# A change to a kernel

A Trainium2 kernel in raw Bass. Each change is traced through the code before it is run; then its result is given, and at the end why.

## The inputs

From the reference program:

~~~python
D_MODEL = 1024
BATCH = 1
SEQ = 256
DEPTH = 2
N_MIXERS = 2
CONV_WIDTH = 3
HEAD_DIM = 64
N_Q_HEADS = D_MODEL // HEAD_DIM
N_KV_HEADS = 4
GROUP = N_Q_HEADS // N_KV_HEADS
WINDOW = 128
BLOCK = 128
D_FF = ((8 * D_MODEL // 3 + 255) // 256) * 256
QKV_WIDTH = (N_Q_HEADS + 2 * N_KV_HEADS) * HEAD_DIM
N_CONV_LAYERS = (DEPTH + 1) // 2
N_ATTN_LAYERS = DEPTH // 2
EPS = 1e-6
DEPTH_2 = 1
N_HEADS = 8
HEAD_DIM_2 = D_MODEL // N_HEADS
ATTN_WIDTH = N_HEADS * HEAD_DIM_2
ROT_DIM = HEAD_DIM_2 // 4
ROPE_THETA = 500000.0
MOBA_BLOCK = 256
MOBA_TOPK = 3
Q_CHUNK = 32
LRU_WIDTH = D_MODEL
LRU_BLOCKS = 4
LRU_BLOCK_WIDTH = LRU_WIDTH // LRU_BLOCKS
CONV_WIDTH_2 = 4
LRU_C = 8.0
D_FF_2 = 4 * D_MODEL
NORM_EPS = 1e-6
MASK_VALUE = -1e30
SPLITS = (ATTN_WIDTH, 2 * ATTN_WIDTH, 3 * ATTN_WIDTH,
          3 * ATTN_WIDTH + LRU_WIDTH, 3 * ATTN_WIDTH + 2 * LRU_WIDTH,
          3 * ATTN_WIDTH + 2 * LRU_WIDTH + D_MODEL)
IN_COLS = 3 * ATTN_WIDTH + 2 * LRU_WIDTH + 2 * D_MODEL
def setup_inputs(seed=0):
    out = dict(first_inputs(seed))
    for name, value in second_inputs(seed + 1).items():
        if name != "x":
            out[name + "_2"] = value
    return out
def setup_inputs(seed=0):
    import zlib
    import numpy as np
    out = dict(_drawn_inputs(seed))
    spreads = {}
    factors = {'attn_q_gain': 5.0,
     'attn_k_gain': 4.958,
     'attn_sinks': 27.234,
     'conv_b_2': 3.382,
     'b_rg_a_2': 58.897,
     'b_rg_i_2': 33.669,
     'mlp_post_norm_2': 2.728}
    for name, (base, spread) in spreads.items():
        noise = np.random.default_rng([zlib.crc32(name.encode()), seed]).standard_normal(out[name].shape)
        drawn = base * np.exp(spread * noise) if base else spread * noise
        out[name] = jnp.asarray(drawn.astype(out[name].dtype))
    for name, factor in factors.items():
        out[name] = (out[name] * factor).astype(out[name].dtype)
    return out
~~~

## The kernel

This version passes the check below. Parts that the changes do not touch are left out, as marked.

~~~python
from contextlib import ExitStack
import concourse.bass as bass
from concourse import mybir
import numpy as np
F32 = mybir.dt.float32
F32R = mybir.dt.float32r
ACT = mybir.ActivationFunctionType
ALU = mybir.AluOpType
AX = mybir.AxisListType
P = 128
TOK = 256
D = 1024
KT = D // P
WARMING = 9
EPS = 1e-6
# ... lines 16 to 19 left out
FF2 = 4096
ROT = 32
ROWS = 48
PIECE = 8 * P
BIG = 1e30
BODIES = [("bx", 4), ("c", 2), ("o", 2), ("up0", 11), ("dn0", 6),
          ("qkv", 3), ("wo", 2), ("up1", 11), ("dn1", 6),
          ("x2", 2), ("q2", 2), ("k2", 2), ("rg", 1), ("v2", 2), ("g2", 2), ("ga", 2), ("gl", 2),
# ... lines 28 to 34 stand in the diff
    B0[_name], T0[_name] = _b, _t
# ... lines 36 to 47 stand in the diff
        if first <= n < first + 24:
            return GROUP_K[(n - first) // 2 % 3][1]
    return 8
def chunk_offset(c):
    short = 0
    for name in ("dn0", "dn1"):
        first = 2 * B0[name]
        short += sum(1 for j in range(4) if first + 3 * j + 2 < c)
    return c * 2 * P * PIECE - short * 2 * P * 2 * P
# ... lines 57 to 64 left out
VEC, NVEC = vec_columns()
CON = {"ones": 0, "half": 128, "ident": 256, "mask": 384, "cos": 768, "sin": 1024}
NCON = 1280
PAIRS1 = HEADS1 // 2
def head1(i):
    tile, half = divmod(i, 2)
    return 4 * (2 * (tile // 4) + half) + tile % 4
def build(nc, bias_in_dram, x_in, stream, vecs_in, sinks_in, cons_in, out):
    with ExitStack() as ctx:
        sb = lambda n, s, d=F32: ctx.enter_context(nc.sbuf_tensor(n, s, d))
        sem = lambda n: ctx.enter_context(nc.semaphore(n))
        raw = sb("raw", [P, 4, 2 * PIECE])
        whi = sb("whi", [P, 4, 8, P], F32R)
        wlo = sb("wlo", [P, 4, 8, P], F32R)
# ... lines 79 to 81 left out
        spill = sb("spill", [P, 4, TOK])
# ... lines 83 to 88 left out
        rbc = sb("rbc", [P, TOK])
# ... lines 90 to 94 left out
        lamb = sb("lamb", [P, 6, KT])
        lam8 = sb("lam8", [P, KT])
        nlam8 = sb("nlam8", [P, KT])
        rtmp = sb("rtmp", [ROWS, 2, TOK])
        rcos = sb("rcos", [P, TOK])
        rsin = sb("rsin", [ROWS, TOK])
        upsq = sb("upsq", [P, 4, TOK])
        scratch = sb("scratch", [P, 1])
        mx = sb("mx", [P, 2, 4])
        nmx = sb("nmx", [P, 2, 4])
        den = sb("den", [P, 2, 4])
        esink = sb("esink", [P, 2, 4])
# ... lines 107 to 113 stand in the diff
        cv = region0.enter_context(nc.sbuf_tensor("cv", [P, KT, TOK], F32))
        region0.close()
        region1 = ExitStack()
        sb1 = lambda n, s: region1.enter_context(nc.sbuf_tensor(n, s, F32))
        qkv = sb1("qkv", [P, 12, TOK])
        lnk = sb1("lnk", [P, 2, TOK])
        kinv = sb1("kinv", [P, 2, TOK])
# ... lines 121 to 127 left out
        bias = sb1("bias", [P, HEADS1, 3 * P])
# ... lines 129 to 146 left out
        bank = [ctx.enter_context(nc.psum_tensor(f"bank{i}", [P, 512], F32)) for i in range(8)]
        STAT, ATT, OUT = 4, 5, 7
        HSUM = 3 * P
        con = lambda name, n, rows=P: cons[0:rows, CON[name]:CON[name] + n]
        vec = lambda name, i: vecs[:, VEC[name] + i:VEC[name] + i + 1]
        small_in = sem("small_in")
        vecs_loaded = sem("vecs_loaded")
# ... lines 154 to 159 stand in the diff
        spilled = sem("spilled")
        pre_added = sem("pre_added")
        scaled = sem("scaled")
        hval_ready = sem("hval_ready")
        relu_ready = sem("relu_ready")
        emptied = sem("emptied")
        rg_emptied = sem("rg_emptied")
        split_hi = sem("split_hi")
        split_lo = sem("split_lo")
        resid = sem("resid")
        squared = sem("squared")
# ... lines 171 to 173 left out
        rbc_ready = sem("rbc_ready")
# ... lines 175 to 227 left out
        gelu_ready = sem("gelu_ready")
        lru_ready = sem("lru_ready")
        lru_hi = sem("lru_hi")
        lru_lo = sem("lru_lo")
        gates_ready = sem("gates_ready")
        merged = sem("merged")
        mrg_hi = sem("mrg_hi")
# ... lines 235 to 244 stand in the diff
        SCALED = {"bx": 0, "up0": 16, "up1": 38}
# ... lines 246 to 256 stand in the diff
            return bank[4 + 2 * (part % 2) + m // 2][:, m % 2 * TOK:(m % 2 + 1) * TOK]
        def q_bank(t):
            return bank[t if t < 4 else 2 + t % 2][:, 0:TOK]
        def conv_acc(t):
            return bank[ATT + t % 2][:, 0:TOK]
        def head_of(r):
            i, odd = divmod(r - HEAD_AT, 3)
            return i if not odd and 0 <= i < HEADS2 else None
        def repeat(eng, count, body):
            if count >= 3:
                with eng.Fori(0, count) as i:
                    body(i)
            else:
                for i in range(count):
                    body(i)
        block = ctx.enter_context(nc.Block())
        @block.sync
        def _(sp):
            sp.dma_start(vecs[:], vecs_in).then_inc(vecs_loaded, 16)
            sp.dma_start(x[:, 0:4, :], x_in[:, 0:4, :]).then_inc(x_loaded[0], 16)
            for p in range(4):
                at = chunk_offset(p // 2)
                src = stream[at:at + 2 * P * PIECE].rearrange("(p n) -> p n", p=P)
                half = slice(p % 2 * PIECE, (p % 2 + 1) * PIECE)
                sp.dma_start(raw[:, p // 2, half], src[:, half])\
                  .then_inc(first_raw[p // 2] if p % 2 == 0 else raw_loaded[p // 2], 16)
                if p == 1:
                    sp.dma_start(x[:, 4:8, :], x_in[:, 4:8, :]).then_inc(x_loaded[1], 16)
            def load(b, h, offset, size, waits):
                if waits:
                    if h == 1:
                        sp.wait_ge(lo_ready, 4 * b - 4)
                    sp.wait_ge(raw_loaded[h], 16 * b)
                    if h == 0:
                        sp.wait_ge(lo_ready, 4 * b - 6)
# ... lines 292 to 297 stand in the diff
                        load(first + i, h, chunk_offset(2 * first) + (2 * i + h) * 2 * P * PIECE, 2 * PIECE, True)
                repeat(sp, count, body)
            sp.dma_start(cons[:], cons_in).then_inc(small_in, 16)
            sp.dma_start(sinks[:], sinks_in).then_inc(small_in, 16)
            for h in range(2):
                sp.wait_ge(raw_loaded[h], 16)
                load(1, h, chunk_offset(2 + h), 2 * PIECE, False)
            loads(2, 5)
            sp.dma_start(bias[:].rearrange("p h k -> p (h k)"), bias_in_dram).then_inc(bias_in, 16)
            loads(7, B0["dn0"] - 7)
            for name, after in (("dn0", "qkv"), ("dn1", "x2")):
                for c in range(12):
# ... lines 310 to 323 stand in the diff
                narrow = dst[:, 0:TOK]
                for i0 in range(0, len(tiles), 2):
                    pair = [(i, tiles[i]) for i in range(i0, min(i0 + 2, len(tiles)))]
                    for i, k in pair:
                        if dst.shape[1] == 2 * TOK:
                            pe.matmul(dst, whi[:, slot, at + i, :], X[:, k, :, :], start=first and i == 0, stop=False)
                        else:
                            pe.matmul(narrow, whi[:, slot, at + i, :], X[:, k, 0, :], start=first and i == 0,
                                      stop=False)
                            pe.matmul(narrow, whi[:, slot, at + i, :], X[:, k, 1, :], start=False, stop=False)
                    for i, k in pair:
                        ins = pe.matmul(narrow, wlo[:, slot, at + i, :], X[:, k, 0, :],
                                        start=False, stop=last and i == len(tiles) - 1)
                return ins
            ring = bank[0:4]
            def acc(i, wide=False):
                return ring[i % 4][:, 0:2 * TOK if wide else TOK]
            def stat(norm):
                if norm == 0:
                    pe.wait_ge(small_in, 32)
                pe.wait_ge(sq_added, SQ0[norm + 1])
                ins = pe.matmul(bank[STAT][:, 0:TOK], con("ones", P), ssum[:], start=True, stop=norm not in LATE)
                if norm in LATE:
                    pe.wait_ge(squared, 8 * norm + 8)
                    ins = pe.matmul(bank[STAT][:, 0:TOK], con("ones", P), sq[:, 1, :], start=False, stop=True)
                ins.then_inc(stat_ready, 1)
# ... lines 350 to 355 stand in the diff
                    if step == "norm":
                        if norm is not None:
                            stat(norm)
                        continue
                    a, b, p = step
                    n, tile = 4 * B0[name] + p, T0[name] + p
                    if a == 0:
                        pe.wait_ge(lo_ready, n + 1)
                        if tile >= 4:
                            pe.wait_ge(emptied, tile - 3)
                    for k in range(a, b):
# ... lines 367 to 369 left out
                        ins = blocks(p, X, [k], acc(p, name in S0), k == 0, k == KT - 1, at=k)
                    if b == KT:
                        ins.then_inc(piece_done, 1)
# ... lines 373 to 377 left out
            def rest(name, X):
                count = dict(BODIES)[name] - 1
# ... lines 380 to 385 left out
            def gated_down(name, split_at):
                for q in range(24):
                    g, c, m = q // 6, q // 2 % 3, q % 2
                    k0, kts = GROUP_K[c]
# ... lines 390 to 415 left out
            def head_sums(t):
# ... lines 417 to 421 left out
                else:
# ... lines 423 to 425 left out
                    for tb in range(2):
                        at = HSUM + 2 * tb
                        ins = pe.matmul(bank[ATT][:, at:at + 2], sq[:, t % 2, tb * P:(tb + 1) * P],
                                        con("half", P)[:, 0:P:P // 2], start=True, stop=True)
                    ins.then_inc(head_stat, 1)
            def q_tile(t, half):
# ... lines 432 to 434 left out
                ins = blocks(t % 4, xa, range(4 * half, 4 * half + 4), q_bank(t), half == 0, half == 1, at=4 * half)
# ... lines 436 to 445 left out
            for f in range(2):
                for tb in range(2):
                    ins = pe.transpose(bank[OUT][:, (2 * tb + f) * P:(2 * tb + f + 1) * P],
# ... lines 449 to 451 left out
            def scores1(i):
# ... lines 453 to 455 left out
                for cols, q_cols, k_cols in ((slice(0, P), slice(0, P), slice(0, P)),
                                             (slice(P, 3 * P), slice(P, 2 * P), slice(0, 2 * P))):
                    for h in range(2):
                        rows = slice(64 * h, 64 * h + 64)
                        ins = pe.matmul(bank[h][:, cols], qkv[rows, 4 + i, q_cols],
                                        qkv[rows, i // 4, k_cols], start=True, stop=True)
                ins.then_inc(scores, 1)
            def turn1(i):
# ... lines 464 to 466 left out
                for h in range(2):
                    for j in range(3):
                        ins = pe.transpose(bank[ATT + h][:, j * P:(j + 1) * P], pr1[:, i % 2, h, j * P:(j + 1) * P],
                                           con("ident", P))
                ins.then_inc(pt_turned, 1)
            def values1(i):
# ... lines 473 to 475 left out
                for h in range(2):
# ... lines 477 to 482 left out
                    ins = pe.matmul(o[:, P:2 * P], v[1], pt[:, 2 * P:3 * P], start=False, stop=True)
# ... lines 484 to 518 left out
            def turn_v(t):
# ... lines 520 to 522 left out
                for tb in range(2):
                    ins = pe.transpose(bank[STAT][:, tb * P:(tb + 1) * P], vfm[:, t % 2, tb * P:(tb + 1) * P],
# ... lines 525 to 537 left out
            def turn2(i):
# ... lines 539 to 544 left out
                for j in range(3):
                    ins = pe.transpose(bank[STAT][:, j * P:(j + 1) * P], pr2[:, i % 2, j * P:(j + 1) * P],
# ... lines 547 to 569 left out
            for r in range(4, AT["ba"]):
                n = R0 + r
                pe.wait_ge(lo_ready, n + 1)
                if AT["rg"] <= r < AT["v2"]:
# ... lines 574 to 576 left out
                    if part == 0:
                        pe.wait_ge(rbc_ready, NORM["pre2"] + 1)
                        pe.wait_ge(taps, 3 * KT)
                    if part >= 2:
                        pe.wait_ge(rg_emptied, 4 * (part - 1))
                    for m in range(4):
                        t = 4 * (part % 2) + m
                        ins = blocks(r % 4, xb, [t // 2 * 2, t // 2 * 2 + 1], rg_acc(part, m), True, True, at=2 * m)
                    ins.then_inc(piece_done, 1)
                else:
                    tile = T0[segment_of(r)] + r - AT[segment_of(r)]
                    pe.wait_ge(emptied, tile - 3)
                    if AT["q2"] <= r - 4 < AT["rg"]:
                        pe.wait_ge(rot_out, r - 4 - AT["q2"] + 1)
                    elif AT["v2"] <= r < AT["v2"] + 4:
                        pe.wait_ge(rot_out, 12 + r - AT["v2"] + 1)
                    blocks(r % 4, xa, range(8), acc(r), True, True).then_inc(piece_done, 1)
                beside(r)
            first_body("ba", xb, None, att_lo, PAIRS1, IN_ORDER)
            rest("ba", xb)
            first_body("bl", xa, None, lru_lo, 0, STAIR)
# ... lines 598 to 619 stand in the diff
                if free:
                    if p % 2 == 0:
                        act.wait_ge(raw_loaded[p // 2], 16 * b + 16)
                    act.wait_ge(piece_done, 4 * b + p - 3)
                slot = (b % 2) * 2 + p // 2
# ... lines 625 to 632 stand in the diff
                act.wait_ge(piece_done, n + 1)
                act.activation(spill[:, slot, :], ring[slot][:, TOK:2 * TOK], ACT.Copy).then_inc(spilled, 1)
            def square(t, norm, src):
                if t >= 2:
                    act.wait_ge(sq_added, SQ0[norm] + max(1, t - 2))
                elif norm > 0 and t == 0:
                    act.wait_ge(sq_added, SQ0[norm])
                elif norm > 0:
                    act.wait_ge(stat_ready, norm)
                act.activation(sq[:, t % 2, :], src, ACT.Square).then_inc(squared, 1)
            def norm_tile(t, gain, norm):
                act.activation(xa[:, t, 0, :], x[:, t, :], ACT.Copy, scale=vec(gain, t)).then_inc(split_hi, 1)
                square(t, norm, x[:, t, :])
            LOGS = "natural_log_exp_and_others"
            def rms(norm):
                act.wait_ge(stat_ready, norm + 1)
                act.activation(lnms[:], bank[STAT][:, 0:TOK], ACT.Ln, scale=1.0 / D, bias=EPS).then_inc(ln_ready, 1)
                act.wait_ge(ln_ready, norm + 1)
                act.activation(rbc[:], lnms[:], ACT.Exp, scale=-0.5).then_inc(rbc_ready, 1)
# ... lines 652 to 686 left out
                spill_tile(4 * (B0["bx"] + i) + p, p)
# ... lines 688 to 749 left out
            def head_rstd(i):
                cols = slice(4 * i, 4 * i + 4)
# ... lines 752 to 812 left out
            def exps(i, sc, pr):
# ... lines 814 to 817 left out
                act.activation(pr[:, s, 0:P], sc[:, s, 0:P], ACT.Exp, bias=nmx[:, s, 0:1],
                               accum_out=den[:, s, 0:1])
                act.activation(pr[:, s, P:3 * P], sc[:, s, P:3 * P], ACT.Exp, bias=nmx[:, s, 1:2],
                               accum_out=den[:, s, 1:2]).then_inc(exped, 1)
# ... lines 822 to 830 left out
            def beside(r):
                if 0 <= r - CONV_AT < 16:
                    t = (r - CONV_AT) // 2
                    if r % 2 == 0:
# ... lines 835 to 838 left out
                        act.activation(conv_acc(t), xl[:, t, 0:TOK], ACT.Identity, scale=vec("conv2", t),
                                       bias=vec("convb2", t)).then_inc(tap0, 1)
# ... lines 841 to 875 left out
                if r - AT["v2"] in (16, 17):
                    half = slice(0, 6) if r == AT["v2"] + 16 else slice(6, KT)
# ... lines 878 to 893 left out
            for r in range(AT["ba"]):
                n = R0 + r
                if AT["rg"] <= r < AT["v2"]:
# ... lines 897 to 899 left out
                    for m in range(4):
                        t = 4 * (part % 2) + m
                        act.activation((rr if part < 2 else ga)[:, t, :], rg_acc(part, m), ACT.Sigmoid,
                                       bias=vec("ba" if part < 2 else "bi", t)).then_inc(rg_emptied, 1)
# ... lines 904 to 908 left out
            for t in range(8):
                next_weights(4 * B0["ba"] + t)
                for k in range(t - 1, t if t < 7 else 8):
                    if k >= 0:
                        act.wait_ge(lru_ready, k + 1)
                        act.activation(xa[:, k, 0, :], xc[:, k, :], ACT.Copy).then_inc(lru_hi, 1)
                if t == 1:
                    act.wait_ge(emptied, T0["gl"] + 8)
                    act.activation(gl[:], gl[:], ACT.Sigmoid).then_inc(gates_ready, 1)
            def merged_hi(t):
                act.wait_ge(merged, t + 1)
                act.activation(xb[:, t, 0, :], z[:, t % 4, :], ACT.Copy).then_inc(mrg_hi, 1)
            for t in range(8):
                next_weights(4 * B0["bl"] + t)
                if t >= 1:
                    merged_hi(t - 1)
            merged_hi(7)
            for t in range(8):
                n = 4 * B0["out2"] + t
                if t < 7:
                    next_weights(n)
# ... lines 930 to 935 stand in the diff
                if t == 7:
                    next_weights(n)
            for t in range(8):
                act.wait_ge(resid, t + 1)
                norm_tile(t, "mpre", NORM["mpre"])
            def up_hi(tile, slot):
                act.wait_ge(relu_ready, tile + 1)
                if not isinstance(tile, int) or tile >= 4:
# ... lines 944 to 974 stand in the diff
                dve.wait_ge(hi_ready, 4 * b + p + 1)
                if free:
                    dve.wait_ge(piece_done, 4 * b + p - 3)
                slot = (b % 2) * 2 + p // 2
                src = raw[:, slot, (p % 2) * kts * P:(p % 2 + 1) * kts * P]
# ... lines 980 to 987 stand in the diff
                return ring[i % 4][:, 0:TOK]
            def sum_tile(at, slot, dst):
                dve.wait_ge(spilled, at + 1)
                dve.tensor_tensor(dst, acc(slot), spill[:, slot, :], ALU.add).then_inc(emptied, 1)
            def scale_sum(tile, at, slot):
                dve.wait_ge(emptied, tile + 1)
                dve.tensor_tensor(z[:, slot, :], z[:, slot, :], rbc[:], ALU.mult).then_inc(scaled, 1)
            def scale_tile(n, slot, dst, by=None):
                dve.wait_ge(piece_done, n + 1)
                dve.tensor_tensor(dst, acc(slot), rbc[:] if by is None else by, ALU.mult).then_inc(emptied, 1)
            def rms(norm):
                dve.wait_ge(rbc_ready, norm + 1)
            def norm_lo(t, gain, split_at):
                dve.wait_ge(split_hi, split_at + t + 1)
                dve.scalar_tensor_tensor(out=xa[:, t, 1, :], in0=x[:, t, :], scalar=vec(gain, t),
                                         in1=xa[:, t, 0, :].bitcast(F32), op0=ALU.mult, op1=ALU.subtract)\
                   .then_inc(split_lo, 1)
# ... lines 1005 to 1007 left out
            dve.scalar_tensor_tensor(out=kgain[:], in0=vec("qg", 0), scalar=HD1 ** -0.5, in1=vec("kg", 0),
                                     op0=ALU.mult, op1=ALU.mult).then_inc(kgain_ready, 1)
# ... lines 1010 to 1053 left out
                sum_tile(S0["bx"] + 4 * i + p, p, z[:, p, :])
# ... lines 1055 to 1256 left out
            for r in range(AT["ba"]):
# ... lines 1258 to 1261 left out
                else:
# ... lines 1263 to 1267 left out
                    if name == "v2":
                        if t >= 2:
                            dve.wait_ge(v2_turned, t - 1)
                        dst = vfm[:, t % 2, :]
                    else:
                        dst = xl[:, t, 3:TOK + 3] if name == "x2" else DST[name][:, t, :]
# ... lines 1274 to 1300 left out
            for t in range(8):
                dve.wait_ge(piece_done, 4 * B0["out2"] + t + 1)
                dve.tensor_copy(mix[:, t, :], acc(t)).then_inc(emptied, 1)
                next_weights(4 * B0["out2"] + t)
            def post_scaled(src, gain, t, done, base):
                if t >= 2:
                    dve.wait_ge(done, base + t - 1)
                dve.scalar_tensor_tensor(out=z[:, t % 2, :], in0=src[:, t, :], scalar=vec(gain, t), in1=rbc[:],
                                         op0=ALU.mult, op1=ALU.mult).then_inc(post_step, 1)
            def post_add(t, at, done):
                dve.wait_ge(post_step, at + t + 1)
                dve.tensor_tensor(x[:, t, :], x[:, t, :], z[:, t % 2, :], ALU.add).then_inc(done, 1)
            dve.wait_ge(rbc_ready, NORM["post2"] + 1)
            post_scaled(mix, "post2", 0, resid, 0)
            for t in range(8):
                if t < 7:
                    post_scaled(mix, "post2", t + 1, resid, 0)
                post_add(t, 0, resid)
                if t >= 1:
# ... lines 1320 to 1355 stand in the diff
                if 1 <= t < (7 if norm in LATE else 8):
                    pool.wait_ge(squared, 8 * norm + t + 1)
                    if t == 1:
                        if norm > 0:
                            pool.wait_ge(stat_ready, norm)
                        pool.tensor_tensor(ssum[:], sq[:, 0, :], sq[:, 1, :], ALU.add).then_inc(sq_added, 1)
                    else:
                        pool.wait_ge(sq_added, SQ0[norm] + t - 1)
                        pool.tensor_tensor(ssum[:], ssum[:], sq[:, t % 2, :], ALU.add).then_inc(sq_added, 1)
            def add_squares(norm):
                for t in range(KT):
                    add_square(t, norm)
            def down(name, norm):
                for t in range(KT):
                    if t % 2 == 0:
                        for s in (t, t + 1):
                            pool.wait_ge(emptied, T0[name] + 2 * t + s - t + 1)
                            pool.tensor_tensor(x[:, s, :], x[:, s, :], z[:, s - t, :], ALU.add).then_inc(pre_added, 1)
# ... lines 1374 to 1409 left out
            for i in range(PAIRS1 + 1):
                if i < PAIRS1:
# ... lines 1412 to 1414 left out
                    for b in range(2):
                        cols, n = (slice(0, P), P) if b == 0 else (slice(P, 3 * P), 2 * P)
                        ins = pool.tensor_tensor(pr1[:, s, :, cols], pr1[:, s, :, cols],
# ... lines 1418 to 1441 left out
            def gated_input(t):
                pool.wait_ge(rg_emptied, 8 + t + 1)
                pool.tensor_tensor(xc[:, t, :], xc[:, t, :], ga[:, t, :], ALU.mult).then_inc(ix_ready, 1)
            for t in range(KT):
                gated_input(t)
            for k in range(KT):
                pool.wait_ge(mult_ready, 1 if k < 6 else 2)
                pool.wait_ge(ix_ready, k + 1)
                pool.tensor_tensor(xl[:, k, 0:TOK], xl[:, k, 0:TOK], xc[:, k, :], ALU.mult).then_inc(bx_ready, 1)
            pool.wait_ge(gelu_ready, 1)
            for k in range(KT):
                pool.wait_ge(scanned, k + 1)
                pool.tensor_tensor(xc[:, k, :], xc[:, k, :], g2[:, k, :], ALU.mult).then_inc(lru_ready, 1)
            for t in range(KT):
                pool.wait_ge(emptied, T0["bl"] + t + 1)
                pool.tensor_tensor(z[:, t % 4, :], z[:, t % 4, :], ga[:, t, :], ALU.add).then_inc(merged, 1)
            add_squares(NORM["post2"])
            add_squares(NORM["mpre"])
            def up_lo(i):
                for p in range(4):
                    pool.wait_ge(upsq_ready, 4 * i + p + 1)
                    pool.wait_ge(split_hi, SPLIT["hid2"] + 4 * i + p + 1)
# ... lines 1464 to 1476 stand in the diff
    part = w[rows][:, cols]
    return part.reshape(-1, P, 2, P).transpose(1, 2, 0, 3).reshape(-1)
def _stream(w):
    out = []
    def columns(m, cols, rows=slice(0, D)):
        out.append(_chunk(m, rows, cols))
    def cols(start):
# ... lines 1484 to 1533 left out
def _constants():
# ... lines 1535 to 1541 left out
    half = ROT // 2
# ... lines 1543 to 1545 left out
    for first, sign in ((0, -1.0), (32, 1.0)):
# ... lines 1547 to 1552 left out
    before = np.where(k > q, q + P - k, BIG)
# ... lines 1554 to 1589 left out
~~~

## The check

Each version is built for the chip and then run in the instruction-level simulator with its race detector on. The run must end, and the outputs must be finite and agree with the reference within bounds. A version can fail by a data race, a semaphore race, a deadlock, NaN or inf, wrong values, a read of memory that it has not written, or a refusal by the build. The simulator fills memory that was never written with NaN and refuses most reads of bytes that still belong to an earlier tile. The race detector takes semaphore waits and drains, with what follows from them, as order. Queue order serves between TensorE's matmuls and transposes, except in the row-tile case below; on another engine it does not order a compute instruction's write after an earlier compute instruction's read, whatever the distance. It also counts as data races, when nothing orders them, two engines on one PSUM bank and 32-partition quadrant, reads included; two matmuls from different row tiles of one tiling mode into one bank and quadrant; and two Pool instructions in which different Q7 cores both read or both write the same 16 partitions, the cores being counted from each operand's start partition. A wait on an engine's compute instruction covers its earlier compute instructions. Most reads of SBUF or PSUM bytes last written under another tensor's name are refused, padding included.

## Change 1, to the kernel above

~~~diff
--- before.py
+++ after.py
@@ -28,7 +28,7 @@
           ("ba", 2), ("bl", 2), ("out2", 2), ("mup", 8), ("mdn", 8)]
 TILES = {"bx": 16, "c": 8, "o": 8, "up0": 44, "dn0": 16, "qkv": 12, "wo": 8, "up1": 44, "dn1": 16,
          "x2": 8, "q2": 8, "k2": 8, "rg": 0, "v2": 8, "g2": 8, "ga": 8, "gl": 8,
-         "ba": 8, "bl": 8, "out2": 8, "mup": 32, "mdn": 16}
+         "ba": 8, "bl": 8, "out2": 8, "mup": 32, "mdn": 0}
 B0, T0 = {}, {}
 _b = _t = 0
 for _name, _n in BODIES:
@@ -36,12 +36,13 @@
     _b += _n
     _t += TILES[_name]
 ALL_BODIES = _b
+UNIT_BODIES = ("mdn",)
 GROUP_K = [(0, 8), (8, 8), (16, 6)]
 S0 = {}
 _s = 0
-for _name in ("bx", "up0", "dn0", "up1", "dn1", "mup", "mdn"):
+for _name in ("bx", "up0", "dn0", "up1", "dn1", "mup"):
     S0[_name] = _s
-    _s += KT if _name in ("dn0", "dn1", "mdn") else TILES[_name]
+    _s += KT if _name in ("dn0", "dn1") else TILES[_name]
 def blocks_of(n):
     for name in ("dn0", "dn1"):
         first = 4 * B0[name]
@@ -107,7 +108,13 @@
         rden = sb("rden", [P, 2, 4])
         region = ExitStack()
         hid = region.enter_context(nc.sbuf_tensor("hid", [P, 32, 2, TOK], F32R))
-        mres = region.enter_context(nc.sbuf_tensor("mres", [P, KT, TOK], F32))
+        mt = region.enter_context(nc.sbuf_tensor("mt", [P, 2, D], F32))
+        gb = region.enter_context(nc.sbuf_tensor("gb", [P, D], F32))
+        diag = region.enter_context(nc.sbuf_tensor("diag", [P, 2, P], F32))
+        msum = region.enter_context(nc.sbuf_tensor("msum", [P, 2, 2], F32))
+        mbase = region.enter_context(nc.sbuf_tensor("mbase", [P, 2], F32))
+        mln = region.enter_context(nc.sbuf_tensor("mln", [P, 2], F32))
+        minv = region.enter_context(nc.sbuf_tensor("minv", [P, 2], F32))
         region.close()
         region0 = ExitStack()
         u = region0.enter_context(nc.sbuf_tensor("u", [P, KT, TOK + 2], F32))
@@ -154,6 +161,7 @@
         x_loaded = [sem("x_loaded0"), sem("x_loaded1")]
         first_raw = [sem("first_raw0"), sem("first_raw1")]
         raw_loaded = [sem("raw_loaded0"), sem("raw_loaded1")]
+        unit_loaded = [sem("unit_loaded0"), sem("unit_loaded1")]
         hi_ready = sem("hi_ready")
         lo_ready = sem("lo_ready")
         piece_done = sem("piece_done")
@@ -235,10 +243,18 @@
         mrg_lo = sem("mrg_lo")
         post_step = sem("post_step")
         upsq_ready = sem("upsq_ready")
-        gained = sem("gained")
-        end_step = sem("end_step")
+        gain_rows = sem("gain_rows")
+        gb_ready = sem("gb_ready")
+        down_done = sem("down_done")
+        msummed = sem("msummed")
+        mbase_ready = sem("mbase_ready")
+        mt_ready = sem("mt_ready")
+        mln_ready = sem("mln_ready")
+        minv_ready = sem("minv_ready")
+        diag_ready = sem("diag_ready")
+        turned_out = sem("turned_out")
         final = sem("final")
-        final_pool = sem("final_pool")
+        final_act = sem("final_act")
         stored = sem("stored")
         SPLIT = {"mix0": 0, "cy": 8, "ffn0": 16, "hid0": 24, "mix1": 46, "ffn1": 54, "hid1": 62, "pre2": 84,
                  "mpre": 92, "hid2": 100}
@@ -246,11 +262,16 @@
         NORM = {"mix0": 0, "ffn0": 1, "mix1": 2, "ffn1": 3, "pre2": 4, "post2": 5, "mpre": 6, "mpost": 7}
         LATE = {NORM[name] for name in ("mix0", "post2", "mpre", "mpost")}
         SQ0 = [sum(6 if m in LATE else 7 for m in range(n)) for n in range(9)]
+        in_units = [b for name in UNIT_BODIES for b in range(B0[name], B0[name] + dict(BODIES)[name])]
+        def UNITS(b):
+            return b in in_units
         R0 = 4 * B0["x2"]
         AT = {name: 4 * B0[name] - R0 for name in ("x2", "q2", "k2", "rg", "v2", "g2", "ga", "gl", "ba")}
         CONV_AT = AT["q2"] - 4
         HEAD_AT = AT["v2"] + 5
         DST = {"x2": xl, "q2": q2, "k2": k2, "g2": g2, "ga": ga, "gl": gl}
+        def k_pairs(raw_slot, i):
+            return raw_slot.rearrange("p (m k c) -> p k m c", m=4, c=P)[:, 2 * i:2 * i + 2, :, :]
         def segment_of(r):
             return [name for name in AT if AT[name] <= r][-1]
         def rg_acc(part, m):
@@ -292,6 +313,15 @@
                     sp.wait_ge(x_loaded[1], 16)
                 src = stream[bass.ds(offset, P * size)].rearrange("(p n) -> p n", p=P)
                 sp.dma_start(raw[:, (b % 2) * 2 + h, 0:size], src).then_inc(raw_loaded[h], 16)
+            def load_half(b, h, chunks):
+                if h == 1:
+                    sp.wait_ge(lo_ready, 4 * b - 4)
+                sp.wait_ge(raw_loaded[h], 16 * b)
+                if h == 0:
+                    sp.wait_ge(lo_ready, 4 * b - 6)
+                dst = raw[:, (b % 2) * 2 + h, :].rearrange("p (g m k) -> p g m k", g=2, m=2)
+                for g, loaded in enumerate((raw_loaded, unit_loaded)):
+                    sp.dma_start(dst[:, g, :, :], chunks[:, g, :, h * 4 * P:(h + 1) * 4 * P]).then_inc(loaded[h], 16)
             def loads(first, count):
                 def body(i):
                     for h in range(2):
@@ -310,14 +340,18 @@
                     load(B0[name] + c // 2, c % 2, chunk_offset(2 * B0[name] + c), 2 * GROUP_K[c % 3][1] * P, True)
                 if after == "qkv":
                     loads(B0["qkv"], B0["dn1"] - B0["qkv"])
-            loads(B0["x2"], ALL_BODIES - B0["x2"])
-            for t in (0, 1, 6, 2, 3, 7, 4, 5):
-                if t < 6:
-                    sp.wait_ge(final, t + 1)
-                else:
-                    sp.wait_ge(final_pool, t - 5)
-                sp.dma_start(out[:, t, :], x[:, t, :]).then_inc(stored, 16)
-            sp.wait_ge(stored, 16 * KT)
+            loads(B0["x2"], B0["mdn"] - B0["x2"])
+            for j in range(8):
+                first = chunk_offset(2 * B0["mdn"] + 8 * (j % 2))
+                chunks = stream[first:first + 16 * P * PIECE].rearrange("(g c p m k) -> c p g m k", g=2, c=4, p=P, m=2)
+                for h in range(2):
+                    load_half(B0["mdn"] + j, h, chunks[j // 2])
+            for done, count, tiles, t in ((final, 1, slice(0, 4), 0), (final, 2, slice(4, 8), 0),
+                                          (final_act, 1, slice(0, 4), 1), (final_act, 2, slice(4, 6), 1),
+                                          (final, 3, slice(6, 8), 1)):
+                sp.wait_ge(done, count)
+                sp.dma_start(out[:, tiles, t * P:(t + 1) * P], x[:, tiles, t * P:(t + 1) * P]).then_inc(stored, 16)
+            sp.wait_ge(stored, 16 * 5)
         @block.tensor
         def _(pe):
             def blocks(slot, X, tiles, dst, first, last, at=0):
@@ -350,6 +384,14 @@
             def keep_warm(count):
                 for _ in range(count):
                     pe.matmul(bank[ATT][:, 0:TOK], con("ones", P), cons[:, 0:TOK], start=True, stop=True)
+            def unit(slot, X, k0, t, dst, first, last):
+                cols = slice(t * P, (t + 1) * P)
+                for k in range(2):
+                    hi, lo = [w[:, slot, 4 * k:4 * k + 4, :] for w in (whi, wlo)]
+                    pe.matmul(dst[:, :], X[:, k0 + k, 0, cols], hi, start=first and k == 0, stop=False)
+                    pe.matmul(dst[:, :], X[:, k0 + k, 0, cols], lo, start=False, stop=False)
+                    ins = pe.matmul(dst[:, :], X[:, k0 + k, 1, cols], hi, start=False, stop=last and k == 1)
+                return ins
             def first_body(name, X, norm, split, split_at, order):
                 seen = 0
                 for step in order:
@@ -598,22 +640,48 @@
             rest("bl", xa)
             first_body("out2", xb, None, mrg_lo, 0, STAIR)
             rest("out2", xb)
-            keep_warm(3)
+            def gain_row(half):
+                if half == 1:
+                    pe.wait_ge(gb_ready, 1)
+                for i in range(4):
+                    ins = pe.matmul(bank[OUT][:, i * P:(i + 1) * P], vec("mpost", 4 * half + i).to_broadcast([P, P]),
+                                    con("ident", P), start=True, stop=True)
+                ins.then_inc(gain_rows, 1)
+            gain_row(0)
             stat(NORM["post2"])
-            keep_warm(4)
+            gain_row(1)
+            keep_warm(2)
             first_body("mup", xa, NORM["mpre"], split_lo, SPLIT["mpre"], ONE_BY_ONE)
             rest("mup", xa)
-            for q in range(32):
-                g, c, m = q // 8, q // 2 % 4, q % 2
-                n, tile = 4 * B0["mdn"] + q, T0["mdn"] + 4 * g + m + (2 if c == 3 else 0)
-                pe.wait_ge(lo_ready, n + 1)
-                if q in (0, 6):
-                    pe.wait_ge(split_lo, SPLIT["hid2"] + (24 if q == 0 else 32))
-                if c in (0, 3):
-                    pe.wait_ge(emptied, tile - 3)
-                blocks(n % 4, hid, range(8 * c, 8 * c + 8), acc(tile, c < 3), c in (0, 3), c >= 2)\
-                    .then_inc(piece_done, 1)
-            stat(NORM["mpost"])
+            def turn_out(t):
+                where = [(bank[0], 0, 4), (bank[1], 4, 8)] if t == 0 else [(bank[2], 0, 4), (bank[3], 4, 6), (bank[4], 6, 8)]
+                if t == 1:
+                    for dst, f0, f1 in where:
+                        pe.matmul(dst[:, 0:(f1 - f0) * P], con("ident", P), x[:, f0:f1, P:2 * P], start=True, stop=False)
+                pe.wait_ge(mt_ready, 3 + t)
+                pe.wait_ge(diag_ready, t + 1)
+                for dst, f0, f1 in where:
+                    for f in range(f0, f1):
+                        ins = pe.matmul(dst[:, (f - f0) * P:(f - f0 + 1) * P], mt[:, t, f * P:(f + 1) * P],
+                                        diag[:, t, :], start=t == 0, stop=t == 0 or f == f1 - 1)
+                    ins.then_inc(turned_out, 1)
+            for j in range(8):
+                b, c, half = B0["mdn"] + j, j // 2, j % 2
+                for t in range(2) if j == 7 else [None]:
+                    for p in range(4):
+                        if t != 1:
+                            pe.wait_ge(lo_ready, 4 * b + p + 1)
+                            pe.wait_ge(split_lo, SPLIT["hid2"] + 8 * c + 2 * p + 2)
+                        if t == 1 and p == 3:
+                            turn_out(0)
+                        for tok in range(2) if t is None else [t]:
+                            ins = unit(p, hid, 8 * c + 2 * p, tok, bank[4 + 2 * half + tok], c == 0 and p == 0,
+                                       c == 3 and p == 3)
+                        if t is None:
+                            ins.then_inc(piece_done, 1)
+                    if t is not None:
+                        ins.then_inc(down_done, 1)
+            turn_out(1)
         @block.scalar
         def _(act):
             def round_weights(b, p, kts=8, free=True):
@@ -625,8 +693,18 @@
                 src = raw[:, slot, (p % 2) * kts * P:(p % 2 + 1) * kts * P]
                 act.activation(whi[:, p, 0:kts, :].rearrange("p k m -> p (k m)"), src, ACT.Copy)\
                    .then_inc(hi_ready, 1)
+            def round_unit(b, p):
+                if p % 2 == 0:
+                    act.wait_ge(raw_loaded[p // 2], 16 * b + 16)
+                    act.wait_ge(unit_loaded[p // 2], 16 * in_units.index(b) + 16)
+                act.wait_ge(piece_done, 4 * b + p - 3)
+                act.activation(whi[:, p, :, :].rearrange("p (k m) c -> p k m c", k=2),
+                               k_pairs(raw[:, (b % 2) * 2 + p // 2, :], p % 2), ACT.Copy).then_inc(hi_ready, 1)
             def next_weights(n):
-                if n + 4 < 4 * ALL_BODIES:
+                b = (n + 4) // 4
+                if UNITS(b):
+                    round_unit(b, n % 4)
+                elif n + 4 < 4 * ALL_BODIES:
                     round_weights((n + 4) // 4, n % 4, blocks_of(n + 4))
             ring = bank[0:4]
             def spill_tile(n, slot):
@@ -930,6 +1008,8 @@
                 act.wait_ge(emptied, T0["out2"] + t + 1)
                 square(t, NORM["post2"], mix[:, t, :])
                 if t == 7:
+                    act.wait_ge(gain_rows, 1)
+                    act.activation(gb[:, 0:512], bank[OUT][:, :], ACT.Copy).then_inc(gb_ready, 1)
                     rms(NORM["post2"])
                 if t == 5:
                     act.preload_act_table_set(LOGS)
@@ -944,31 +1024,44 @@
                     act.wait_ge(split_lo, SPLIT["hid2"] + tile - 3)
                 act.activation(upsq[:, slot, :], z[:, slot, :], ACT.Square).then_inc(upsq_ready, 1)
                 act.activation(hid[:, tile, 0, :], z[:, slot, :], ACT.Square).then_inc(split_hi, 1)
-            def squared_up(i):
+            def squared_up(i, weights):
+                first = isinstance(i, int) and i == 0
                 for p in range(4):
-                    if isinstance(i, int) and i == 0 and p == 0:
+                    if first and p == 0:
                         rms(NORM["mpre"])
                     spill_tile(4 * (B0["mup"] + i) + p, p)
-                    round_weights(B0["mup"] + i + 1, p)
-                    if p > 0 or not isinstance(i, int):
+                    weights(B0["mup"] + i + 1, p)
+                    if p > 0 or not first:
                         up_hi(4 * i + p - 1, (p - 1) % 4)
-            squared_up(0)
-            repeat(act, 7, lambda i: squared_up(i + 1))
+            squared_up(0, round_weights)
+            act.wait_ge(gain_rows, 2)
+            act.activation(gb[:, 512:], bank[OUT][:, :], ACT.Copy).then_inc(gb_ready, 1)
+            repeat(act, 6, lambda i: squared_up(i + 1, round_weights))
+            squared_up(7, round_unit)
             up_hi(31, 3)
-            for q in range(32):
-                n = 4 * B0["mdn"] + q
-                t = 2 * (q // 8) + q % 2
-                if q // 2 % 4 == 2:
-                    spill_tile(n, q % 2)
+            for n in range(4 * B0["mdn"], 4 * ALL_BODIES - 4):
                 next_weights(n)
-                if q // 2 % 4 == 3:
-                    act.wait_ge(emptied, T0["mdn"] + 4 * (q // 8) + q % 2 + 3)
-                    square(t, NORM["mpost"], mres[:, t, :])
-                    if t >= 6:
-                        act.wait_ge(squared, 8 * NORM["mpost"] + t + 1)
-                        act.activation(mres[:, t, :], mres[:, t, :], ACT.Copy, scale=vec("mpost", t))\
-                           .then_inc(gained, 1)
-            rms(NORM["mpost"])
+            def square_sum(half, t):
+                act.activation(spill[:, 2 * t:2 * t + 2, :].rearrange("p a b -> p (a b)"), bank[4 + 2 * half + t][:, :],
+                               ACT.Square, accum_out=msum[:, t, half:half + 1]).then_inc(msummed, 1)
+            act.wait_ge(piece_done, 4 * (ALL_BODIES - 1))
+            for t in range(2):
+                square_sum(0, t)
+            for t in range(2):
+                act.wait_ge(down_done, t + 1)
+                act.wait_ge(msummed, t + 1)
+                square_sum(1, t)
+                act.wait_ge(msummed, 3 + t)
+                act.wait_ge(mbase_ready, t + 1)
+                act.activation(mln[:, t:t + 1], msum[:, t, 1:2], ACT.Ln, scale=1.0 / D, bias=mbase[:, t:t + 1])\
+                   .then_inc(mln_ready, 1)
+                act.wait_ge(mln_ready, t + 1)
+                act.activation(minv[:, t:t + 1], mln[:, t:t + 1], ACT.Exp, scale=-0.5).then_inc(minv_ready, 1)
+            for i, (tiles, b) in enumerate(((slice(0, 4), bank[2]), (slice(4, 6), bank[3]))):
+                act.wait_ge(turned_out, 3 + i)
+                n = tiles.stop - tiles.start
+                act.activation(x[:, tiles, P:2 * P], b[:, 0:n * P].rearrange("p (a b) -> p a b", a=n), ACT.Copy)\
+                   .then_inc(final_act, 1)
         @block.vector
         def _(dve):
             def rest_weights(b, p, kts=8, free=True):
@@ -980,8 +1073,18 @@
                 dve.tensor_tensor(wlo[:, p, 0:kts, :].rearrange("p k m -> p (k m)"), src,
                                   whi[:, p, 0:kts, :].rearrange("p k m -> p (k m)").bitcast(F32), ALU.subtract)\
                    .then_inc(lo_ready, 1)
+            def rest_unit(b, p):
+                dve.wait_ge(hi_ready, 4 * b + p + 1)
+                dve.wait_ge(piece_done, 4 * b + p - 3)
+                dve.tensor_tensor(wlo[:, p, :, :].rearrange("p (k m) c -> p k m c", k=2),
+                                  k_pairs(raw[:, (b % 2) * 2 + p // 2, :], p % 2),
+                                  whi[:, p, :, :].rearrange("p (k m) c -> p k m c", k=2).bitcast(F32),
+                                  ALU.subtract).then_inc(lo_ready, 1)
             def next_weights(n):
-                if n + 4 < 4 * ALL_BODIES:
+                b = (n + 4) // 4
+                if UNITS(b):
+                    rest_unit(b, n % 4)
+                elif n + 4 < 4 * ALL_BODIES:
                     rest_weights((n + 4) // 4, n % 4, blocks_of(n + 4))
             ring = bank[0:4]
             def acc(i):
@@ -1320,36 +1423,48 @@
                     norm_lo(t - 1, "mpre", SPLIT["mpre"])
             dve.wait_ge(resid, 8)
             norm_lo(7, "mpre", SPLIT["mpre"])
-            def squared_up(i):
+            def squared_up(i, weights):
+                first = isinstance(i, int) and i == 0
                 for p in range(4):
-                    if isinstance(i, int) and i == 0 and p == 0:
+                    if first and p == 0:
                         rest_weights(B0["mup"] + 1, 0)
                         rms(NORM["mpre"])
-                    if not isinstance(i, int):
+                    if not first:
                         dve.wait_ge(split_hi, SPLIT["hid2"] + 4 * i + p - 3)
                     sum_tile(S0["mup"] + 4 * i + p, p, z[:, p, :])
                     dve.wait_ge(emptied, T0["mup"] + 4 * i + p + 1)
                     dve.scalar_tensor_tensor(out=z[:, p, :], in0=z[:, p, :], scalar=0.0, in1=rbc[:],
                                              op0=ALU.max, op1=ALU.mult).then_inc(relu_ready, 1)
-                    if not isinstance(i, int) or p > 0:
-                        rest_weights(B0["mup"] + i + 1, p)
-            squared_up(0)
-            repeat(dve, 7, lambda i: squared_up(i + 1))
-            for q in range(32):
-                t = 2 * (q // 8) + q % 2
-                if q // 2 % 4 == 2:
-                    sum_tile(S0["mdn"] + t, q % 2, mres[:, t, :])
-                if q // 2 % 4 == 3:
-                    dve.wait_ge(piece_done, 4 * B0["mdn"] + q + 1)
-                    dve.wait_ge(emptied, T0["mdn"] + 4 * (q // 8) + q % 2 + 1)
-                    dve.tensor_tensor(mres[:, t, :], acc(2 + q % 2), mres[:, t, :], ALU.add).then_inc(emptied, 1)
-                next_weights(4 * B0["mdn"] + q)
-            rms(NORM["mpost"])
-            post_scaled(mres, "mpost", 0, final, 0)
-            for t in range(6):
-                if t < 5:
-                    post_scaled(mres, "mpost", t + 1, final, 0)
-                post_add(t, 8, final)
+                    if not first or p > 0:
+                        weights(B0["mup"] + i + 1, p)
+            squared_up(0, rest_weights)
+            repeat(dve, 6, lambda i: squared_up(i + 1, rest_weights))
+            squared_up(7, rest_unit)
+            for n in range(4 * B0["mdn"], 4 * ALL_BODIES - 4):
+                next_weights(n)
+            def gained_half(half, t):
+                dve.wait_ge(msummed, 2 * half + t + 1)
+                dve.tensor_tensor(mt[:, t, half * 512:(half + 1) * 512], bank[4 + 2 * half + t][:, :],
+                                  gb[:, half * 512:(half + 1) * 512], ALU.mult).then_inc(mt_ready, 1)
+            dve.wait_ge(gb_ready, 2)
+            for t in range(2):
+                gained_half(0, t)
+                dve.tensor_scalar(mbase[:, t:t + 1], msum[:, t, 0:1], 1.0 / D, EPS, ALU.mult, ALU.add)\
+                   .then_inc(mbase_ready, 1)
+            for t in range(2):
+                gained_half(1, t)
+                dve.wait_ge(minv_ready, t + 1)
+                dve.tensor_scalar(diag[:, t, :], con("ident", P), minv[:, t:t + 1], None, ALU.mult)\
+                   .then_inc(diag_ready, 1)
+                if t == 0:
+                    for half in range(2):
+                        tiles = slice(4 * half, 4 * half + 4)
+                        dve.wait_ge(turned_out, half + 1)
+                        dve.tensor_tensor(x[:, tiles, 0:P], bank[half][:, :].rearrange("p (a b) -> p a b", a=4),
+                                          x[:, tiles, 0:P], ALU.add).then_inc(final, 1)
+            dve.wait_ge(turned_out, 5)
+            dve.tensor_copy(x[:, 6:8, P:2 * P], bank[4][:, 0:2 * P].rearrange("p (a b) -> p a b", a=2))\
+               .then_inc(final, 1)
         @block.gpsimd
         def _(pool):
             def add_square(t, norm):
@@ -1464,13 +1579,6 @@
                     pool.tensor_tensor(hid[:, 4 * i + p, 1, :], upsq[:, p, :], hid[:, 4 * i + p, 0, :].bitcast(F32),
                                        ALU.subtract).then_inc(split_lo, 1)
             repeat(pool, 8, up_lo)
-            add_squares(NORM["mpost"])
-            pool.wait_ge(rbc_ready, NORM["mpost"] + 1)
-            pool.wait_ge(gained, 2)
-            for t in (6, 7):
-                pool.tensor_tensor(mres[:, t, :], mres[:, t, :], rbc[:], ALU.mult).then_inc(end_step, 1)
-                pool.wait_ge(end_step, t - 5)
-                pool.tensor_tensor(x[:, t, :], x[:, t, :], mres[:, t, :], ALU.add).then_inc(final_pool, 1)
 def _tiles(v):
     return np.asarray(v).reshape(-1, P).T
 def _chunk(w, rows, cols):
~~~

### Trace

1. The diff, hunk by hunk.
 - `TILES["mdn"]` becomes 0, `UNIT_BODIES` is added, and `mdn` leaves `S0`.
 - `mres` gives way to `mt`, `gb`, `diag`, `msum`, `mbase`, `mln`, `minv`.
 - New semaphores include `unit_loaded[0..1]`, `gain_rows`, `gb_ready`, `down_done` and the end-chain ones. `gained`, `end_step`, `final_pool` go.
 - `in_units`, `UNITS` and `k_pairs` are added.
 - Sync: `load_half` makes two DMAs per raw half, `raw_loaded` for g=0 and `unit_loaded` for g=1. There are five stores.
 - TensorE: `unit` writes banks 4 to 7; `gain_row` writes bank 7; `turn_out` writes banks 0 to 4.
 - ScalarE: `round_unit`, the `gb` copies, `square_sum`, Ln/Exp and two output copies.
 - VectorE: `rest_unit`, `gained_half`, `mbase`, `diag` and the final adds.
 - Pool: the final norm work is removed.

2. Do the weight indices agree? For `j`, `first` starts at chunk `2*B0+8*(j%2)`, eight chunks as `(g c p m k)` with k=1024. `chunks[j//2]` takes K chunk c. `h*4*P` selects 512 columns, four K tiles. A raw half is then (g,m) x 512 = 2048 floats, the full slot. `k_pairs` reads `(m k c)` with m=4, c=128, hence k=4, and takes `2*i:2*i+2`. Piece p therefore holds K tiles `8c+2p` and `8c+2p+1`, which matches `unit(p, hid, 8 * c + 2 * p, ...)`. `_chunk` lays out `[p, m, ktile, c]`, so the values line up.

3. Are the `unit` operands legal? The stationary operand is `X[:, k0 + k, 0, cols]`, 128 columns; the moving operand is `[P,4,128]`, 512 columns; the output is one 2 KiB bank. The first matmul of each group has start at c=0, p=0, k=0, and each (half, tok) has its own bank. Interleaved groups do not share a zero region.

4. Piece counts. `next_weights` runs to `4*ALL_BODIES-5`, so body 7's four pieces are rounded, with `piece_done >= 4b+p-3` last asking for body 6's pieces. Body 7 increments `down_done` instead. `square_sum(0, .)` waits `4*(ALL_BODIES-1)`, covering j=6, the last half-0 body. The counts close.

5. Now the loads. Can both DMAs of a half, and those of the next body, be told apart? Quoted: for h=1 `lo_ready >= 4b-4`, then `sp.wait_ge(raw_loaded[h], 16 * b)`, then for h=0 `sp.wait_ge(lo_ready, 4 * b - 6)`, then two `dma_start`s, one incrementing `raw_loaded[h]` and one `unit_loaded[h]`. Let B = `B0["mdn"]`.
 - j=0, h=0: `raw_loaded[0] >= 16B`, `lo_ready >= 4B-6`; issues G0 (raw to 16B+16) and U0 (unit to 16).
 - j=1, h=0: b=B+1. It waits `raw_loaded[0] >= 16B+16`, which is G0 alone, and `lo_ready >= 4B-2`, which is pieces 0 and 1 of body B-1, the last `mup` body. It then issues G1 and U1.
 Nothing here says that U0 has landed.

6. Does `lo_ready` imply U0 indirectly? U0 is first waited for in `round_unit(B, 0)`: `act.wait_ge(unit_loaded[p // 2], 16 * in_units.index(b) + 16)`, value 16, in `squared_up(7, round_unit)`. Piece 0 of body B makes `lo_ready` 4B+1. The j=1 wait asks only 4B-2, reached during `squared_up(6)`, which prepares body B-1. So SP may issue U1 while U0 is in flight and before ScalarE's wait for 16. For h=1 the wait is `lo_ready >= 4B`, still without any piece of body B.

7. Could queue order rescue it? Both DMAs come from SP, but the Trainium skill's DMA page says completion is not FIFO per issuing engine, and that two DMAs in flight on one semaphore can fill each other's counts. U0's and U1's increments can jointly, or U1's alone, meet `unit_loaded[0] >= 16`. The original `load` avoids this by waiting `raw_loaded[h] >= 16*b` before each new increment; `load_half` carries that wait over for `raw_loaded` and has no counterpart for `unit_loaded`.

8. Middle trip j=4, h=0: `lo_ready >= 4(B+4)-6` covers two pieces of body B+2, whose unit half was waited for. U3 remains unconfirmed when U4 is issued, while ScalarE's wait for U3 is 64. The last trip j=7 has the same gap with U6. A premature pass would also let `round_unit` read `raw` columns 1024 to 2047 before they land.

9. `gb` is written at `out2`, t=7, earlier than `mres` ever was, at an offset beyond `hid`'s 64 KiB and `mt`'s 8 KiB. Whether live tensors overlap it depends on regions in left-out lines, so this stays undecided. Within the new names, `mt`, `gb`, `diag`, `mbase`, `mln`, `minv` and `msum` are each written before their printed reads.

10. `gain_row`: the broadcast column as stationary against `ident` gives gain[j] in every row. Half 1 waits `gb_ready >= 1` before rewriting bank 7; ScalarE copies half 1 after `gain_rows >= 2`. Later units on bank 7 wait `split_lo`, which follows that copy through `split_hi`.

11. Bank 4 in `turn_out(1)`: the identity matmul comes before `mt_ready >= 4`. Is it still being read? `turn_out(0)` already waited `mt_ready >= 3`, which includes `gained_half(0, 0)`, itself behind `msummed >= 1`. Both readers of bank 4 have finished.

12. End-chain deadlock? `mt_ready` 3 needs `msummed` 3, which needs `down_done` 1, issued before `turn_out(0)`. `diag_ready` 1 needs `minv_ready` 1, whose `mbase_ready` 1 came earlier. VectorE's `turned_out` 2 precedes its t=1 work, and TensorE reaches both parts of `turn_out(0)` without that work. No cycle appears.

13. Final values: t=0 adds x on VectorE; t=1 seeds x through `ident` with start, then accumulates without start. The stores wait `final` 1 to 3 and `final_act` 1 and 2, which match the increments. These places hold.

14. Weighing: arithmetic, banks and end chain close; the hidden region layout is the one open item. The certain fault is `unit_loaded`: its wait of 16 can be met by increments of either body's unordered DMA. The forecast is a report of a semaphore race; the possible early read of `raw` is its consequence and ranks behind it.

Verdict before the run: it fails with a semaphore race (chance of passing: 10 in 100).

### Result

The version failed with a semaphore race.

~~~text
SemaphoreRace: Activation (I-7976) waits for semaphore $108 unit_loaded0 >= 16, which can be met by SP (I-433) (incremented it to 16) and also by SP (I-441) (incremented it to 32): on hardware the wait may pass after either.
~~~

## Trying a fix

Step 5 found it. Activation's I-7976 is `round_unit`'s wait for `unit_loaded0` >= 16; SP's I-433 and I-441 are the unit DMAs of j=0 and j=1, h=0. From the second `mdn` body on, `load_half` must wait for 16 * j on `unit_loaded[h]` before the next increment, on both halves.

~~~diff
--- before.py
+++ after.py
@@ -320,4 +320,6 @@
                 if h == 0:
                     sp.wait_ge(lo_ready, 4 * b - 6)
+                if b > B0["mdn"]:
+                    sp.wait_ge(unit_loaded[h], 16 * in_units.index(b))
                 dst = raw[:, (b % 2) * 2 + h, :].rearrange("p (g m k) -> p g m k", g=2, m=2)
                 for g, loaded in enumerate((raw_loaded, unit_loaded)):
~~~

Each unit DMA is now issued after SP has seen the full count of the previous one on that half, so its increment is ordered after those that ScalarE's wait counts. The awaited DMA is always already issued and depends on nothing later, so no cycle arises. No semaphore or memory is added. The remaining risk is a fault hidden behind this one, above all `gb` overlapping a live tensor in left-out regions, or the earlier use of bank 7. Chance of passing: 77 in 100.

The patched version passed the check.

The run confirms that SP's wait on `unit_loaded[h]` closes the race, and the risks the forecast named, `gb` overlapping a live tensor and the earlier use of bank 7, drew no report; the patched version was not run on a chip. It is a cure. As the wait precedes both `dma_start`s, the `raw_loaded` DMA too gives up its overlap with the preceding body's unit DMA on that half.

## Why change 1 failed

The deciding rule is that, where the increments that a wait counts are DMAs', an increment which it did not count is safe only when it is ordered after that wait, or after the increments that the wait counted. The message shows a case with neither order, and the Trainium skill's page "DMA: Bandwidth & Descriptors" gives the reason: a DMA's sixteen increments come from engines that finish independently, so those of a later DMA in flight can fill the count while some of the earlier DMA's are still outstanding. Before the change `load` kept that order with `sp.wait_ge(raw_loaded[h], 16 * b)`.

By that page a chip is exposed too: old weights could be read (not run).

The trace in hindsight. Steps 5 to 7 decided it, and the message bears out what they predicted.

Step 8 holds: 4(B+4)-6 = 4B+10, which covers two pieces of body B+2, so U2's wait is reached, while U3 stays open as stated.

Step 9 rested on left-out region lines and stayed open. The patched version keeps the printed `gb` lines, and the check raises nothing there; the chip is not thereby settled. The code of steps 10 to 13 likewise passes unchanged.

To carry over. When a change puts DMAs on a new semaphore, check for each wait on it that every increment it does not count is ordered after that wait, or after the increments that it counts. A wait on the issuing engine before the next DMA, as `load` has for `raw_loaded`, is one way to get that order.
